# A change to a kernel

A Trainium2 kernel in raw Bass. Each change is traced through the code before it is run; then its result is given, and at the end why.

## The inputs

From the reference program:

~~~python
D_MODEL = 2048
BATCH = 1
SEQ = 256
DEPTH = 1
MIX_WIDTH = D_MODEL
POOL_WIDTH = MIX_WIDTH // 2
RWKV_WIDTH = MIX_WIDTH - POOL_WIDTH
POOL_WINDOWS = (2, 4, 8, 16)
N_POOL_GROUPS = len(POOL_WINDOWS)
POOL_GROUP = POOL_WIDTH // N_POOL_GROUPS
HEAD_SIZE = 64
N_RWKV_HEADS = RWKV_WIDTH // HEAD_SIZE
D_DECAY_LORA = 64
D_AAA_LORA = 64
D_MV_LORA = 32
D_GATE_LORA = 160
D_FF = 4 * D_MODEL
D_PLE = 256
NORM_EPS = 1e-6
GN_EPS = 64e-5
SHIFT_WIDTH = 3 * RWKV_WIDTH + D_DECAY_LORA + D_AAA_LORA + D_GATE_LORA
IN_WIDTH = POOL_WIDTH + SHIFT_WIDTH
GLA_HEADS = 4
GLA_DK = D_MODEL // 16
GLA_DV = D_MODEL // 8
GLA_GATE_RANK = 16
GLA_GATE_TAU = 16.0
GLA_CHUNK = 64
CONV_WIDTH = 4
NSA_HEADS = 8
NSA_KV_HEADS = 2
NSA_GROUP = NSA_HEADS // NSA_KV_HEADS
NSA_HEAD_DIM = 128
CMP_BLOCK = 32
CMP_STRIDE = 16
CMP_HIDDEN = 128
SEL_BLOCK = 64
SEL_TOPK = 16
WINDOW = 512
Q_BLOCK = 128
D_FF_2 = -(-8 * D_MODEL // (3 * 256)) * 256
EPS = 1e-6
NEG = -1e30
GLA_QK = GLA_HEADS * GLA_DK
def setup_inputs(seed=0):
    out = dict(first_inputs(seed))
    for name, value in second_inputs(seed + 1).items():
        if name != "x":
            out[name + "_2"] = value
    return out
def setup_inputs(seed=0):
    import zlib
    import numpy as np
    out = dict(_drawn_inputs(seed))
    spreads = {}
    factors = {'attn_norm': 3.089,
     'k_k': 6.054,
     'gn_g': 6.863,
     'gn_b': 6.575,
     'mlp_norm': 2.685,
     'ple_norm': 174.383,
     'attn_norm_g_2': 4.241,
     'gla_gate_w2_2': 3.24,
     'gla_gate_b_2': 64.0,
     'gla_norm_g_2': 6.719,
     'nsa_q_norm_g_2': 8.0,
     'nsa_kc_norm_g_2': 200.0,
     'nsa_ks_norm_g_2': 26.646,
     'nsa_kw_norm_g_2': 23.585,
     'cmp_k_pos_2': 8.0,
     'cmp_v_pos_2': 22.983,
     'ffn_norm_g_2': 12.669}
    for name, (base, spread) in spreads.items():
        noise = np.random.default_rng([zlib.crc32(name.encode()), seed]).standard_normal(out[name].shape)
        drawn = base * np.exp(spread * noise) if base else spread * noise
        out[name] = __import__('jax').numpy.asarray(drawn.astype(out[name].dtype))
    for name, factor in factors.items():
        out[name] = (out[name] * factor).astype(out[name].dtype)
    return out
~~~

## The kernel

This version passes the check below. Parts that the changes do not touch are left out, as marked.

~~~python
from contextlib import ExitStack
import numpy as np
import concourse.bass as bass
from concourse import mybir
F32 = mybir.dt.float32
ALU = mybir.AluOpType
ACT = mybir.ActivationFunctionType
AX = mybir.AxisListType.X
P = 128
T = 256
TT = T // P
D = 2048
KT = D // P
# ... lines 14 to 27 left out
NH, KVH, DH = 8, 2, 128
GRP = NH // KVH
CB, CST = 32, 16
NB = (T - CB) // CST + 1
# ... lines 32 to 93 left out
def build(nc, inp, consts, out):
# ... lines 95 to 102 left out
    def r32(ap, early=False):
        end = ap.offset + sum((n - 1) * step for step, n in list(ap.ap)[1:])
        known = places[ap.tensor.name]
        if ap.tensor.name == "arena":
            known = known[-EARLY:] if early else known[:-EARLY]
        for c, n, t in known:
            if c <= ap.offset and end < c + n:
                return bass.AP(tensor=t, offset=ap.offset - c, ap=[[n, P]] + [list(d) for d in ap.ap][1:])
    def high_of(ap, early=False):
        return r32(ap, early).bitcast(F32)
    xs = sbuf("xs", [P, TT, D], (RW, 2048))
    actT = sbuf("actT", [P, KT, T], (0, KT * T))
# ... lines 115 to 120 left out
    HIW_AT, XH_AT, HTH_AT, HTL_AT = 16896, 12336, 0, 4144
# ... lines 122 to 128 left out
    arena = sbuf("arena", [P, NA], *R32_AT)
    PS = ctx.enter_context(nc.psum_tensor("PS", [P, 8, 512], F32))
    S = {n: ctx.enter_context(nc.semaphore(n)) for n in SIGNALS.split()}
    def con(name):
        at, n = CONST_AT[name]
        return cst[:, at:at + n]
    def col(name, i=0):
        return pcol[:, COL[name] + i:COL[name] + i + 1]
# ... lines 137 to 152 left out
    ident, tri, eye64 = con("ident"), con("tri"), con("eye64")
# ... lines 154 to 166 left out
    LO, HI = slice(0, C), slice(C, P)
# ... lines 168 to 216 left out
    RB = con("levels")[:, 0:T]
# ... lines 218 to 229 left out
    TOK = {"n2": (HTH, HTL), "n3": (HTH, HTL), "n4": (XH, actT), "n5": (XH, HTL)}
# ... lines 231 to 237 left out
    GOQ = area(HTL_AT, 16, T)
    CV = area(GC + 4096, 16, T)
    OT = area(GC + 4096, TT, RW)
    XC = [area(10288 + 992 * i, CB, 31) for i in range(2)]
    actf = actT[:, :, :].rearrange("p k t -> p (k t)")
# ... lines 243 to 258 left out
    CW2 = [area(24576 + 128 * i, P) for i in range(2)]
    PTAB = [area(24832 + 128 * i, P)[0:CB] for i in range(2)]
    HB = [area(25088 + 2 * i, 2) for i in range(2)]
    HID = [area(25092 + 30 * i, 2 * NB) for i in range(2)]
    KCMP = area(25152, 2 * NB)
    KCSQ = area(25182, 2 * NB)
    QKG = area(25212, 3)
    QRS, RSP = area(25215, TT, NH), area(25231, TT, NH)
    VCMP = area(24064, KVH, DH)[0:NB]
    PCM = area(24320, TT, NH, NB)
    PSW = [area(HIW_AT, 2, NH, P), area(XH_AT, 2, NH, T)]
    PTR = [area(8240 + 512 * i, 512) for i in range(4)]
    PTC = [area(10288 + 512 * i, 512)[0:NB] for i in range(4)]
    PT_BANKS = (2, 3, 6, 7)
    HIO = [area(at, 1024) for at in (18944, 19968, HTL_AT, HTL_AT + 1024)]
    first_sums = [PS[:, 4:6, :], PS[:, 6:8, :], PS[:, 4:6, :], PS[:, 4:6, :]]
    XH2 = HTH
    W = {n: a[0] if n not in ("final_norm", "x", "p") else a for n, a in inp.items()}
    W_final = inp["final_norm"]
    xin, xout = (a.rearrange("o (t p) d -> p (o t) d", p=P) for a in (inp["x"], out))
    def wcols(name, c0, n=CW, k0=0, nk=KT):
        return W[name].rearrange("(k p) n -> p k n", p=P)[:, k0:k0 + nk, c0:c0 + n]
    N_WAG, N_KRV, N_POOL, N_SMALL, N_OUT, N_F1, N_GATE = 0, 1, 7, 9, 10, 14, 46
    N_GLA, N_KCVC, N_KSVS, N_KWVW, N_GOQ, N_CMP, N_OUT2, N_REST2, N_F2, N_END = 50, 54, 55, 56, 57, 61, 62, 64, 66, 104
    F1_PARTS = 4
    F2_PARTS, F2_GROUPS = 3, 3
# ... lines 285 to 298 left out
    def counts(units, j):
        q = units.index(j)
# ... lines 301 to 309 left out
    def _(sp):
        def load(n, dsts, srcs, i=None, per=2):
            for h in range(2):
                if n >= 2:
                    whole = n - 2 in (N_POOL, N_POOL + 1, N_SMALL)
                    sp.wait_ge(S["w_used"], used(n - 2, i, per, 4 if whole else 2 * (h + 1)))
                sp.dma_start(dsts[h], srcs[h]).then_inc(S[f"w_loaded{2 * (n % 2) + h}"], 16)
        def k_halves(n, name, c0, nc=CW, k0=0, nk=KT // 2, i=None, per=2, step=0, k_step=0):
            w = W[name].rearrange("(k p) n -> p k n", p=P)
            dsts, srcs = [], []
            for h in range(2):
                m = nk if isinstance(nk, int) else nk[h]
                first = nk if isinstance(nk, int) else nk[0]
                ks = slice(k0 + h * first, k0 + h * first + m) if i is None or not k_step else \
                    slice(i * k_step + k0 + h * first, i * k_step + k0 + h * first + m)
                cs = slice(c0, c0 + nc) if i is None or not step else slice(i * step + c0, i * step + c0 + nc)
# ... lines 326 to 328 left out
        def column_halves(n, name, c0, i=None, per=2, step=0):
            w = W[name].rearrange("(k p) n -> p k n", p=P)
            dsts, srcs = [], []
            for h in range(2):
                at = c0 + h * CW // 2
                dsts.append(ring[:, n % 2, 4096 * h:4096 * (h + 1)].rearrange("p (k n) -> p k n", k=KT))
                srcs.append(w[:, :, slice(at, at + CW // 2) if i is None else slice(i * step + at, i * step + at + CW // 2)])
# ... lines 336 to 376 left out
        sp.wait_ge(S["w_used"], used(N_SMALL))
# ... lines 378 to 393 left out
        cw = slot(N_CMP % 2).rearrange("p k n -> p (k n)").rearrange("p (s l h) -> p s l h", s=2, l=CB)
        load(N_CMP, [cw[:, 0], cw[:, 1]], [W[f"cmp_{n}_w1_2"].rearrange("(l d) h -> d l h", d=DH) for n in ("k", "v")])
# ... lines 396 to 414 left out
    def _(pe):
# ... lines 416 to 432 left out
        def split_rows(n, g, tokens, i=None, per=2, fresh=None):
            xh, xl = tokens
            for j in range(4):
# ... lines 436 to 440 left out
                for f in range(2):
# ... lines 442 to 447 left out
                    if f:
                        mm.then_inc(S["w_used"], 1)
# ... lines 450 to 463 left out
        def split_tokens(n, out, xh, xl, i=None, per=2, units=UNITS[4], ready=None, after=None):
            for q, j in enumerate(units):
# ... lines 466 to 474 left out
                mm.then_inc(S["w_used"], counts(units, j))
# ... lines 476 to 505 left out
        rows_out(0, half(0)[0:32, 2, :], 32, f0=2 * P).then_inc(S["w_used"], 4)
        def split_kr(n):
            pe.wait_ge(S["z_copied"], n)
            for j in range(4):
# ... lines 510 to 519 left out
                mm.then_inc(S["w_used"], 1)
        def krv(n):
            loaded(n)
            pe.wait_ge(S["z_copied"], n)
            chunk_rows(n, n % 2).then_inc(S["w_used"], 4)
# ... lines 525 to 564 left out
        def pool_tile(q, half):
# ... lines 566 to 576 left out
            if half:
                mm.then_inc(S["w_used"], 1)
# ... lines 579 to 667 left out
        mm.then_inc(S["w_used"], 2)
# ... lines 669 to 674 left out
        mm.then_inc(S["w_used"], 2)
# ... lines 676 to 687 left out
        for i in range(F1_PARTS):
# ... lines 689 to 700 left out
            for g in range(4):
# ... lines 702 to 705 left out
                if i == F1_PARTS - 1 and g == 1:
                    pe.wait_ge(S["side_copied"], 1)
# ... lines 708 to 734 left out
        def half_unit(n, q):
# ... lines 736 to 748 left out
            mm.then_inc(S["w_used" if e else "half_used"], 1)
        for n in range(N_KCVC, N_GOQ):
# ... lines 751 to 753 left out
            if n == N_KSVS:
                pe.wait_ge(S["w_low"], NARROW)
                for k in range(KT):
                    mm = three(PS[0:SWM, 4, 0:T], (SWH[:, k, :], SW[:, k, :]), (XH[:, k, :], actT[:, k, :]),
# ... lines 758 to 767 left out
        def gla_scores(n):
            lhs, rhs = (CV[:, 4:8, :], CV[:, 0:4, :]) if n == 0 else (WD[(n - 1) % 2],) * 2
            if n == 0:
                pe.wait_ge(S["silu_qk"], 1)
                pe.wait_ge(S["lb_in"], 1)
                pe.wait_ge(S["side_copied"], 4)
# ... lines 774 to 783 left out
        def gate_query(c, *units, between=None):
            n = N_GOQ + c
            for j in units:
                if j == 0:
                    pe.wait_ge(S["groups_read"], 10 + c)
                    pe.wait_ge(S["side_copied"], min(c + 2, 3))
# ... lines 790 to 832 left out
        for i in range(2):
            mm = pe.matmul(PS[:, 4 + i, :], con("ones"), KSQ[:, 2 * i:2 * i + 2, :].rearrange("p a b -> p (a b)"),
                           start=True, stop=True)
        mm.then_inc(S["k_sums"], 1)
        pe.wait_ge(S["nsq_ready"], 2)
        for t in range(TT):
            for h in range(NH):
                mm = pe.matmul(PS[:, 6, t * NH + h:t * NH + h + 1], QSQ[:, h, t * P:(t + 1) * P], con("ones")[:, 0:1],
                               start=True, stop=True)
        mm.then_inc(S["k_sums"], 1)
# ... lines 843 to 854 left out
        cw = slot(N_CMP % 2).rearrange("p k n -> p (k n)").rearrange("p (s l h) -> p s l h", s=2, l=CB)
        def compress(i, ls):
            for l in ls:
                mm = pe.matmul(PS[:, 3, i * 31:(i + 1) * 31], cw[:, i, l, :], XC[i][:, l, :], start=(l == 0), stop=(l == CB - 1))
            return mm
        pe.wait_ge(S["pos_loaded"], 64)
        pe.wait_ge(S["groups_read"], 14)
        for i in range(2):
            mm = pe.transpose(PS[:, 2, i * CB:(i + 1) * CB], PTAB[i], ident[0:CB, 0:CB])
# ... lines 864 to 868 left out
        pe.wait_ge(S["side_copied"], 6)
        for f in (2, 3):
            gate_query(3, f, between=lambda q: compress(0, range(8 * (q - 4), 8 * (q - 3))))
            scan_step(f - 1)
        def scores(t, s):
            nk = (t + 1) * P
            for h in range(NH):
                u = (t * 2 + s) * NH + h
                if u >= 3:
                    pe.wait_ge(S["sc_read"], u - 2)
                pe.matmul(PS[:, u % 3, 0:nk], GOQ[:, 8 + h, t * P:(t + 1) * P], NK[:, 4 + 2 * s + h // GRP, 0:nk],
                          start=True, stop=True).then_inc(S["sc_ready"], 1)
        def block_scores(t):
            for h in range(NH):
                mm = pe.matmul(PS[:, 3, h * NB:(h + 1) * NB], GOQ[:, 8 + h, t * P:(t + 1) * P],
                               KCMP[:, h // GRP * NB:(h // GRP + 1) * NB], start=True, stop=True)
            mm.then_inc(S["cs_ready"], 1)
        pe.wait_ge(S["groups_read"], 15)
        pe.wait_ge(S["nk_ready"], 2)
# ... lines 888 to 895 stand in the diff
            pe.wait_ge(S["on_ready"], t + 1)
            for m in range(8):
# ... lines 898 to 919 stand in the diff
                        x, tok = 2 * (q % 4) + k, slice(t * P, (t + 1) * P)
# ... lines 921 to 934 stand in the diff
            o = PS[:, kv, :]
            def turned(q):
                (s, kt), g = parts[q], g0 + q
                if g >= 4:
                    pe.wait_ge(S["pt_copied"], g - 3)
                pe.wait_ge(S["prob_ready"], t * 3 + s + 1)
                for j in range(GRP):
                    h, dst = kv * GRP + j, PS[:, PT_BANKS[g % 4], j * P:(j + 1) * P]
                    if s == 2:
                        mm = pe.transpose(dst[0:NB], PCM[:, t, h, :], ident)
# ... lines 945 to 949 left out
            first_half(meanwhile)
            if t:
                pe.wait_ge(S["att_out"], kv + 1)
            for q, (s, kt) in enumerate(parts):
                g = g0 + q
                pe.wait_ge(S["pt_copied"], g + 1)
                if s == 2:
                    mm = pe.matmul(o, VCMP[:, kv, :], PTC[g % 4], start=False, stop=True)
                else:
                    mm = pe.matmul(o, VSW[:, s, kt, kv * DH:(kv + 1) * DH], PTR[g % 4], start=(q == 0), stop=False)
# ... lines 960 to 967 left out
        first_half(10, 11)
        attention(1, 0, 12)
        attention(1, 1, 13)
        first_half(14, 15)
        pe.wait_ge(S["att_out"], TT * KVH)
        for c in range(4):
# ... lines 974 to 976 left out
            for j in (2 * (c % 2), 2 * (c % 2) + 1):
                pe.wait_ge(S["w_low"], split_count(n, j))
                wh, wl = (a.rearrange("p (k n) -> p k n", k=4) for a in (HIW[j], unit_at(n % 2, j)))
                for k in range(4):
                    for t in range(TT):
                        x, tok = 8 + j % 2 * 4 + k, slice(t * P, (t + 1) * P)
                        mm = three(pair[c % 2][:, t, :], (XH2[:, x, tok], actT[:, x, tok]), (wh[:, k, :], wl[:, k, :]),
                                   x == 8, x == KT - 1)
                mm.then_inc(S["w_used"], 1)
                if j % 2 == 0 and c:
                    turn("n5", c - 1)
        def ffn2_part(n, groups, silus, sums, i=None, per=F2_N):
# ... lines 989 to 1004 left out
            for g in range(4):
# ... lines 1006 to 1009 left out
                split_tokens(n + 2 * groups + g, pair[g % 2], lambda k: HTH[:, k, :], lambda k: actT[:, k, :], i, per, units,
# ... lines 1011 to 1015 left out
    def _(act):
# ... lines 1017 to 1021 left out
        def copy(dst, src, scale=1.0):
            return act.activation(dst, src, ACT.Copy, scale=scale)
# ... lines 1024 to 1038 left out
        def tokens_high(p, gain, c):
            banks = 2 if p == "n4" else 4
            for j in (2 * c, 2 * c + 1):
                act.wait_ge(S["norm_turned"], KT // 2 * NORMS[p] + j + 1)
                for q in range(2):
                    k = 2 * j + q
                    by = gain4[:, k:k + 1] if p == "n4" else col(gain, k)
                    ins = copy(r32(TOK[p][0][:, k, :]), PS[:, 8 - banks + j % banks, q * T:(q + 1) * T], by)
# ... lines 1047 to 1050 left out
        def high(n, js, i=None, per=2, units=UNITS[4], free=False):
            for j in js:
# ... lines 1053 to 1055 left out
                if not free:
                    act.wait_ge(S["w_used"], used(n - 1, i, per, j + 1))
                copy(r32(HIW[j]), unit_at(n % 2, j)).then_inc(S["w_high"], counts(units, j))
# ... lines 1059 to 1064 left out
        copy(pcol[:], PS[:, 0, 0:2 * P]).then_inc(S["z_copied"], 1)
# ... lines 1066 to 1074 left out
        for h in range(2):
            copy(r32(XH1[:, 8 * h:8 * h + 8, :], True), actT[:, 8 * h:8 * h + 8, :]).then_inc(S["x1_high"], 1)
        def high1(n, *js):
            for j in js:
                if j % 2 == 0:
                    act.wait_ge(S[f"w_loaded{2 * (n % 2) + j // 2}"], 16 * (n // 2 + 1))
                if n > N_KRV or j >= 2:
                    act.wait_ge(S["w_used"], 4 * n + j - 1)
                copy(r32(HIW1[j % 2], True), unit_at(n % 2, j)).then_inc(S["in_high"], 1)
        high1(1, 0, 1)
        act.wait_ge(S["w_used"], used(N_WAG))
        copy(Z[:, 24:26, 1:ZW], half(0)[:, 0:2, :])
        copy(Z[0:32, 26, 1:ZW], half(0)[0:32, 2, :]).then_inc(S["z_copied"], 1)
# ... lines 1088 to 1091 left out
        def z_out(n):
            act.wait_ge(S["w_used"], used(n))
# ... lines 1094 to 1119 left out
        link(act.activation(tmp2, lw, ACT.Exp, scale=KAPPA))
        act.activation(lw, lw, ACT.Exp, scale=-KAPPA).then_inc(S["head_acts"], 1)
# ... lines 1122 to 1127 left out
        copy(kk.rearrange("p m t -> p (m t)"), banks4).then_inc(S["head_acts"], 1)
        z_out(6)
        for g in range(2 * (NCH - 1)):
            c, m0 = g // 2, g % 2 * 4
            act.wait_ge(S["bk_turned"], g + 1)
            copy(BKtok(c)[:, m0:m0 + 4, :], PS[:, 4 + g % 4, :].rearrange("p (m j) -> p m j", m=4)).then_inc(S["bk_copied"], 1)
        def pool_in(q):
            act.wait_ge(S["w_used"], used(N_POOL + q // 4, unit=q % 4 + 1))
            copy(ZP[:, q, 16:PW], PS[:, pool_bank(q), 0:T]).then_inc(S["z_copied"], 1)
        pool_in(0)
        pool_in(1)
        for g in range(4):
            act.wait_ge(S["d_turned"], g + 1)
            copy(Di[:, 2 * g:2 * g + 2].rearrange("p m c j -> p (m c j)"), PS[:, g, :]).then_inc(S["d_ready"], 1)
# ... lines 1142 to 1149 left out
        for c in range(NCH):
            act.wait_ge(S["u_ready"], c + 1)
            copy(UV(c)[LO, :, 0, :], PS[LO, 1, :].rearrange("p (m i) -> p m i", m=HM)).then_inc(S["u_placed0"], 1)
            if c < 3:
                pool_in(5 + c)
            if c < NCH - 1:
                act.wait_ge(S["sd_ready"], c + 1)
                copy(UV(c + 1)[LO, :, 0, :], SD[(c + 1) % 2][LO]).then_inc(S["s_placed0"], 1)
# ... lines 1158 to 1167 left out
        act.wait_ge(S["w_used"], used(N_SMALL, unit=2))
        for m in range(HM):
            copy(actT[:, m, :], PS[:, m // 2, m % 2 * T:(m % 2 + 1) * T], col("pool_scale", m)).then_inc(S["pool_out"], 1)
        act.wait_ge(S["pool_out"], HM)
        def mixer_high(h):
            copy(r32(XH[:, 8 * h:8 * h + 8, :]), actT[:, 8 * h:8 * h + 8, :]).then_inc(S["mixed_high"], 1)
        mixer_high(0)
        act.wait_ge(S["w_used"], used(N_SMALL))
        copy(GT.rearrange("p m t -> p (m t)"), banks4).then_inc(S["gate_copied"], 1)
# ... lines 1177 to 1183 left out
        for i in range(F1_PARTS):
            for c in range(8):
# ... lines 1186 to 1190 left out
                if i == F1_PARTS - 1:
                    if c == 0:
                        act.wait_ge(S["side_turned"], 2)
                        copy(pT.rearrange("p k t -> p (k t)"), PS[:, 4, :]).then_inc(S["side_copied"], 1)
# ... lines 1195 to 1197 left out
                if c < 4:
                    act.wait_ge(S["w_used"], used(n, i, 8))
                    act.activation(by_half(RQ[c % 2]), out_rows(c % 2), ACT.Relu).then_inc(S["ffn1_relu"], 1)
        for c in range(4):
# ... lines 1202 to 1209 left out
            act.wait_ge(S["w_used"], used(n))
# ... lines 1211 to 1215 left out
        def high_half(n, *qs):
            for q in qs:
                if q % 4 == 0:
                    act.wait_ge(S[f"w_loaded{2 * (n % 2) + q // 4}"], 16 * (n // 2 + 1))
                if n == N_KCVC and q < 4:
                    act.wait_ge(S["w_used"], used(n - 1, unit=q // 2 + 1))
                elif q % 2:
                    act.wait_ge(S["w_used"], 4 * n + (q - 4) // 2 + 1)
                else:
                    act.wait_ge(S["half_used"], 4 * (n - N_KCVC) + (q - 4) // 2 + 1)
                copy(r32(HIH[q % 4]), half_at(n % 2, q)).then_inc(S["w_high"], 1)
# ... lines 1227 to 1239 left out
        def values_out(n):
            act.wait_ge(S["groups_read"], 10 + n - N_KSVS)
            for t in range(TT):
                ins = copy(VSW[:, n - N_KSVS, t], pair[n % 2][:, t, T:2 * T], rs_n4[:, t:t + 1])
            ins.then_inc(S["side_copied"], 1)
# ... lines 1245 to 1252 left out
        act.wait_ge(S["w_used"], used(N_GLA + 3))
        copy(r32(SWH), SW).then_inc(S["w_high"], 1)
# ... lines 1255 to 1266 left out
        link(act.activation(Q1, Q1, ACT.Exp, scale=-1.0))
# ... lines 1268 to 1270 left out
        act.activation(gates.rearrange("p t j -> p (t j)"), PS[:, 5, 0:48], ACT.Sigmoid).then_inc(S["side_copied"], 1)
# ... lines 1272 to 1277 left out
        act.activation(Q1, LB, ACT.Exp, scale=1 / GTAU)
        act.activation(K4, K4, ACT.Exp, scale=1 / GTAU)
# ... lines 1280 to 1295 left out
        def v_copy(t):
            act.wait_ge(S["gv_turned"], t + 1)
            copy(VTOK[:, t, :], PS[:, 4 + 2 * t:6 + 2 * t, :].rearrange("p b n -> p (b n)")).then_inc(S["gkv_copied"], 1)
        def o_copy(t):
            act.wait_ge(S["go_ready"], 2 * t + 2)
            copy(OT[:, t, :], PS[:, 4:6, :].rearrange("p b n -> p (b n)")).then_inc(S["o_copied"], 1)
        act.wait_ge(S["gk_turned"], 1)
        copy(KTOK.rearrange("p t h d -> p (t h d)"), PS[:, 6:8, :].rearrange("p b n -> p (b n)")).then_inc(S["gkv_copied"], 1)
# ... lines 1304 to 1308 left out
        for i in range(2):
            copy(XC[i][:, :, 30:31], PS[:, 2, i * CB:(i + 1) * CB].unsqueeze(2)).then_inc(S["side_copied"], 1)
        act.wait_ge(S["nk_ready"], 2)
        o_copy(0)
        def o_root(t):
            act.wait_ge(S["gn_var"], TT + t + 1)
            act.activation(small[:, 32:36], small[:, 28:32], ACT.Sqrt).then_inc(S["gn_root"], 1)
        def high_first(*qs):
            for q in qs:
                n, j = N_OUT2 + q // 8, q % 8 // 2
                if q % 4 == 0:
                    act.wait_ge(S[f"w_loaded{2 * (n % 2) + j // 2}"], 16 * (n // 2 + 1))
# ... lines 1321 to 1327 stand in the diff
                    act.wait_ge(S["half_used"], 4 * (N_CMP - N_KCVC) + (q - 4) // 2 + 1)
                copy(r32(HIO[q % 4]), half_at(n % 2, q % 8)).then_inc(S["w_high"], 1)
        def exps(t, *kinds):
            for s in kinds:
                act.wait_ge(S["max_ready"], t * 3 + s + 1)
                for h in range(NH):
                    a = PCM[:, t, h, :] if s == 2 else PSW[t][:, s, h, :]
                    ins = act.activation(a, a, ACT.Exp, bias=MX[:, t, s, h:h + 1], accum_out=SM[:, t, s, h:h + 1])
                ins.then_inc(S["exp_done"], 1)
        def attention_high(t, kv):
            k = 8 + kv * GRP
            copy(r32(XH2[:, k:k + GRP, t * P:(t + 1) * P]), PS[:, kv, :].rearrange("p (h t) -> p h t", h=GRP))\
                .then_inc(S["att_high"], 1)
        act.wait_ge(S["groups_read"], 15)
# ... lines 1342 to 1365 stand in the diff
        high_first(9, 10, 11)
        for kv in range(KVH):
            act.wait_ge(S["pt_used"], 3 * (kv + 1))
            attention_high(0, kv)
        high_first(12, 13)
        g = 3 * KVH
        for kv in range(KVH):
            for s, kt in [(s, kt) for s in range(2) for kt in range(TT)] + [(2, 0)]:
                act.wait_ge(S["pt_ready"], g + 1)
                act.wait_ge(S["pt_used"], g - 3)
                if s == 2:
                    ins = copy(PTC[g % 4], PS[0:NB, PT_BANKS[g % 4], :])
                else:
                    ins = copy(PTR[g % 4], PS[:, PT_BANKS[g % 4], :])
                ins.then_inc(S["pt_copied"], 1)
                g += 1
            high_first(14 + kv)
            if kv:
                high(N_REST2, (0,), free=True)
            act.wait_ge(S["pt_used"], g)
            attention_high(1, kv)
        act.wait_ge(S["w_used"], used(N_OUT2 + 1, unit=3))
# ... lines 1388 to 1413 left out
    def _(v):
# ... lines 1415 to 1438 left out
        def tokens_low(p, gain, c):
            banks = 2 if p == "n4" else 4
            th, tl = TOK[p]
            for j in (2 * c, 2 * c + 1):
                v.wait_ge(S["x_high"], XSPLIT[p] + j + 1)
                for q in range(2):
                    k = 2 * j + q
                    by = gain4[:, k:k + 1] if p == "n4" else col(gain, k)
                    ins = v.scalar_tensor_tensor(r32(tl[:, k, :]), PS[:, 8 - banks + j % banks, q * T:(q + 1) * T], by,
                                                 high_of(th[:, k, :]), ALU.mult, ALU.subtract)
                ins.then_inc(S["x_low"], 1)
        def low(n, js, i=None, per=2, units=UNITS[4]):
            for j in js:
                v.wait_ge(S["w_high"], split_count(n, j, i, per) + (counts(units, j) - 1))
                u = unit_at(n % 2, j)
                v.tensor_tensor(r32(u), u, high_of(HIW[j]), ALU.subtract).then_inc(S["w_low"], counts(units, j))
        def add_out(w, g, at, by=None):
            v.wait_ge(S["w_used"], w)
# ... lines 1457 to 1462 left out
        def columns(c):
            return slice(CW * c, CW * (c + 1))
# ... lines 1465 to 1473 left out
        for j in range(0, KT // 2, 2):
            v.wait_ge(S["norm_turned"], j + 1)
            for q in range(2):
                k = 2 * j + q
                ins = v.tensor_scalar(actT[:, k, :], PS[:, 4 + j % 4, q * T:(q + 1) * T], col("attn_norm", k), None, ALU.mult)
            ins.then_inc(S["n1_dve"], 1)
        for h in range(2):
            v.wait_ge(S["x1_high"], h + 1)
            x = slice(8 * h, 8 * h + 8)
            v.tensor_tensor(r32(XL1[h], True), actT[:, x, :], high_of(XH1[:, x, :], True), ALU.subtract).then_inc(S["x1_low"], 1)
        def low1(n, *js):
            for j in js:
                v.wait_ge(S["in_high"], 4 * (n - N_KRV) + j + 1)
                u = unit_at(n % 2, j)
                v.tensor_tensor(r32(u), u, high_of(HIW1[j % 2], True), ALU.subtract).then_inc(S["in_low"], 1)
# ... lines 1489 to 1492 left out
        v.tensor_tensor(DIF[:, 0:2, :], Z[:, 24:26, 0:T], Z[:, 24:26, 1:ZW], ALU.subtract)
        link(v.tensor_tensor(DIF[0:32, 2, :], Z[0:32, 26, 0:T], Z[0:32, 26, 1:ZW], ALU.subtract))
# ... lines 1495 to 1499 left out
        def shift(q, dif):
            link(v.tensor_tensor(dif, Z[:, 8 * q:8 * q + 8, 0:T], Z[:, 8 * q:8 * q + 8, 1:ZW], ALU.subtract))
# ... lines 1502 to 1620 left out
        def mixer_low(h):
            v.wait_ge(S["mixed_high"], h + 1)
            x = actT[:, 8 * h:8 * h + 8, :]
            v.tensor_tensor(r32(x), x, high_of(XH[:, 8 * h:8 * h + 8, :]), ALU.subtract).then_inc(S["sum_step"], 1)
# ... lines 1625 to 1633 left out
        v.tensor_tensor(actT[:, 8:16, :], actT[:, 8:16, :], GT, ALU.mult).then_inc(S["mixed"], 1)
# ... lines 1635 to 1643 left out
        for i in range(F1_PARTS):
            for c in range(8):
# ... lines 1646 to 1658 left out
                if 1 <= c <= 4:
                    v.wait_ge(S["ffn1_high"], i * 4 + c)
                    tiles = slice(4 * (c - 1), 4 * c)
                    v.tensor_tensor(r32(actT[:, tiles]), RQ[(c - 1) % 2], high_of(XH[:, tiles]), ALU.subtract).then_inc(S["ffn1_low"], 1)
# ... lines 1663 to 1684 left out
        def low_half(n, *qs):
            for q in qs:
                v.wait_ge(S["w_high"], half_count(n, q))
                u = half_at(n % 2, q)
                v.tensor_tensor(r32(u), u, high_of(HIH[q % 4]), ALU.subtract).then_inc(S["w_low"], 1)
# ... lines 1690 to 1700 left out
        def group_out(c):
            n = N_GLA + c
            v.wait_ge(S["w_used"], used(n))
# ... lines 1704 to 1733 left out
        def keys_out(n):
            v.wait_ge(S["w_used"], used(n))
# ... lines 1736 to 1743 left out
        def level_diffs(*levels):
            for n in levels:
# ... lines 1746 to 1749 left out
                v.tensor_tensor(halves(WD[n % 2], w, 1), halves(LB, w, 1), ref, ALU.subtract).then_inc(S["level_diff"], 1)
# ... lines 1751 to 1768 left out
        def gate_query(c):
            v.wait_ge(S["w_used"], used(N_GOQ + c))
            if c == 2:
                v.wait_ge(S["k_sums"], 2)
            m = 4 * (c + 2) % 16
            times_rows(by_half(GOQ[:, m:m + 4, :]), out_rows((N_GOQ + c) % 2)).then_inc(S["groups_read"], 1)
# ... lines 1775 to 1788 left out
        v.tensor_tensor(r32(SW), SW, high_of(SWH), ALU.subtract).then_inc(S["w_low"], 1)
# ... lines 1790 to 1801 left out
        for h in range(GH):
            ins = v.tensor_scalar(LB[:, h, :], PS[:, 6 + h // 2, h % 2 * T:(h % 2 + 1) * T], col("gla_gate_b_2", h), None, ALU.add)
# ... lines 1804 to 1806 left out
        link(v.scalar_tensor_tensor(LB, LB, 0.0, Q1, ALU.min, ALU.subtract))
        for h in range(GH):
            ins = v.tensor_tensor_scan(LB[:, h, :], con("keep"), LB[:, h, :], 0.0, ALU.mult, ALU.add)
        link(ins)
        lbf = LB.rearrange("p h (c j) -> p (h c) j", c=NCH)
        v.tensor_tensor(K4.rearrange("p h (c j) -> p (h c) j", c=NCH), along(lbf[:, :, C - 1], C), lbf, ALU.subtract)\
# ... lines 1813 to 1844 left out
        v.wait_ge(S["k_sums"], 1)
        for i in range(2):
            ins = v.tensor_scalar(RK[:, i], PS[:, 4 + i, :], 1.0 / DH, EPS, ALU.mult, ALU.add)
        ins.then_inc(S["k_var"], 1)
        v.wait_ge(S["k_sums"], 2)
        v.tensor_scalar(QRS.rearrange("p t h -> p (t h)"), PS[:, 6, 0:TT * NH], 1.0 / DH, EPS, ALU.mult, ALU.add)\
# ... lines 1851 to 1866 left out
        link(v.tensor_scalar(QRS, QRS, DH ** -0.5, None, ALU.mult))
# ... lines 1868 to 1874 left out
        def low_first(*qs):
            for q in qs:
                n = N_OUT2 + q // 8
                v.wait_ge(S["w_high"], half_count(n, q % 8))
                u = half_at(n % 2, q % 8)
                v.tensor_tensor(r32(u), u, high_of(HIO[q % 4]), ALU.subtract).then_inc(S["w_low"], 1)
        def add_first(c):
            v.wait_ge(S["w_used"], 4 * N_OUT2 + 2 * c + 2)
# ... lines 1883 to 1895 left out
        def scores_out(t, s):
            nk = (t + 1) * P
            for h in range(NH):
                u = (t * 2 + s) * NH + h
                v.wait_ge(S["sc_ready"], u + 1)
                v.scalar_tensor_tensor(PSW[t][:, s, h, :], PS[:, u % 3, 0:nk], QRS[:, t, h:h + 1],
                                       con("causal")[:, 2 * P - nk:2 * P] if t else con("causal")[:, P:2 * P],
                                       ALU.mult, ALU.add).then_inc(S["sc_read"], 1)
        def block_scores_out(t):
            v.wait_ge(S["cs_ready"], t + 1)
            v.tensor_tensor(PCM[:, t], PS[:, 3, 0:NH * NB].rearrange("p (h n) -> p h n", h=NH), along(QRS[:, t, :], NB), ALU.mult)\
                .then_inc(S["cs_read"], 1)
            v.wait_ge(S["cs_read"], t + 1)
            link(v.tensor_tensor(PCM[:, t], PCM[:, t], over(con("cmpbias")[:, t * NB:(t + 1) * NB], NH), ALU.add))
        def maxima(t, *kinds):
            for s in kinds:
                if s < 2:
                    v.wait_ge(S["sc_read"], (t * 2 + s + 1) * NH)
                link(v.tensor_reduce(MX[:, t, s, :], PCM[:, t] if s == 2 else PSW[t][:, s], AX, ALU.max))
                v.tensor_scalar(MX[:, t, s, :], MX[:, t, s, :], -1.0, None, ALU.mult).then_inc(S["max_ready"], 1)
        def probs(t, s):
            a = PCM[:, t] if s == 2 else PSW[t][:, s]
            v.wait_ge(S["exp_done"], t * 3 + s + 1)
            link(v.reciprocal(WT[:, t, s, :], SM[:, t, s, :]))
            gate = gates[:, t, :].rearrange("p (h j) -> p j h", j=3)[:, (s + 1) % 3, :]
            link(v.tensor_tensor(WT[:, t, s, :], WT[:, t, s, :], gate, ALU.mult))
            if s == 2:
                link(v.tensor_tensor(a, a, over(con("cmpseen")[:, t * NB:(t + 1) * NB], NH), ALU.mult))
            v.tensor_tensor(a, a, along(WT[:, t, s, :], a.shape[2]), ALU.mult).then_inc(S["prob_ready"], 1)
        def turned_out(g):
            v.wait_ge(S["pt_ready"], g + 1)
            if g >= 4:
                v.wait_ge(S["pt_used"], g - 3)
            if g % 3 == 2:
                ins = v.tensor_copy(PTC[g % 4], PS[0:NB, PT_BANKS[g % 4], :])
            else:
                ins = v.tensor_copy(PTR[g % 4], PS[:, PT_BANKS[g % 4], :])
            ins.then_inc(S["pt_copied"], 1)
        def attention_low(t, kv):
            v.wait_ge(S["att_high"], t * KVH + kv + 1)
# ... lines 1936 to 1976 stand in the diff
        probs(1, 0)
        add_first(1)
        for g in range(3):
            turned_out(g)
        low_first(9)
        probs(1, 1)
        for g in range(3, 6):
            turned_out(g)
        low_first(10, 11)
        probs(1, 2)
        for kv in range(KVH):
            attention_low(0, kv)
        low_first(12, 13)
        add_first(2)
        for kv in range(KVH):
            low_first(14 + kv)
            if kv:
                low(N_REST2, (0,))
            attention_low(1, kv)
# ... lines 1996 to 2006 left out
        def ffn2_part(n0, groups, muls, i=None, last=False):
# ... lines 2008 to 2010 left out
            for c, (units, after) in enumerate(zip(plan, plan[1:])):
# ... lines 2012 to 2017 left out
                if c % 2 == 0 and 2 <= c <= 2 * groups:
                    m = c // 2 - 1
                    v.wait_ge(S["ffn2_high"], at(muls + m + 1))
                    tiles = slice(4 * m, 4 * m + 4)
                    v.tensor_tensor(r32(actT[:, tiles]), RQ[1], high_of(HTH[:, tiles]), ALU.subtract).then_inc(S["ffn2_low"], 1)
                if not (last and c == len(plan) - 2):
                    low(n + 1, after[:-1], i, F2_N, after)
                if c < 2 * groups and c % 2 == 0:
                    if i == c == 0:
                        copy_rows(2)
                    v.wait_ge(S["w_used"], used(n, i, F2_N))
                    times_rows(by_half(RQ[0]), out_rows(0)).then_inc(S["ffn2_scaled"], 1)
                elif c < 2 * groups:
                    v.wait_ge(S["w_used"], used(n, i, F2_N))
# ... lines 2032 to 2040 left out
    def _(pool):
# ... lines 2042 to 2049 left out
        pool.wait_ge(S["w_used"], used(N_KRV + 3))
# ... lines 2051 to 2058 left out
        for m in range(HM):
            ins = pool.tensor_scalar(bonus[:, m, :], bonus[:, m, :], col("gn_b", m), None, ALU.add)
        ins.then_inc(S["bonus_done"], 1)
        for m in range(HM):
# ... lines 2063 to 2069 left out
            pool.tensor_tensor(src[:, 16:32], src[:, 16:32], con("invcnt")[:, 16 * g:16 * g + 16], ALU.mult)
            link(pool.tensor_scalar(src[:, 32:PW], src[:, 32:PW], 0.5 ** (g + 1), None, ALU.mult))
            link(pool.tensor_tensor(ZP[:, m, 16:PW], src[:, 16:PW], ZP[:, m, 16:PW], ALU.subtract))
# ... lines 2073 to 2076 left out
        for i in range(F1_PARTS):
            for c in range(4):
                pool.wait_ge(S["ffn1_relu"], i * 4 + (c + 1))
                r = RQ[c % 2]
                pool.tensor_tensor(r32(XH[:, 4 * c:4 * c + 4]), r, r, ALU.mult)
# ... lines 2082 to 2091 left out
        pool.wait_ge(S["w_used"], used(N_GLA - 1))
# ... lines 2093 to 2103 left out
        pool.tensor_tensor(QSQ, GOQ[:, 8:16, :], GOQ[:, 8:16, :], ALU.mult).then_inc(S["nsq_ready"], 1)
        pool.wait_ge(S["gsc_summed"], len(GLA_HALF))
        for i, n in enumerate(("k", "v")):
            pool.dma_start(PTAB[i], W[f"cmp_{n}_pos_2"]).then_inc(S["pos_loaded"], 16)
            pool.dma_start(CW2[i], W[f"cmp_{n}_w2_2"]).then_inc(S["pos_loaded"], 16)
        pool.wait_ge(S["gv_turned"], 2)
        for i in range(2):
            for kv in range(KVH):
# ... lines 2112 to 2116 left out
        for i in range(F2_PARTS):
            for m in range(F2_GROUPS):
                pool.wait_ge(S["ffn2_mul"], i * F2_GROUPS + (m + 1))
                pool.tensor_tensor(r32(HTH[:, 4 * m:4 * m + 4]), RQ[1], one, ALU.mult).then_inc(S["ffn2_high"], 1)
        for m in range(F2_LAST):
            pool.wait_ge(S["ffn2_mul"], F2_PARTS * F2_GROUPS + m + 1)
            pool.tensor_tensor(r32(HTH[:, 4 * m:4 * m + 4]), RQ[1], one, ALU.mult).then_inc(S["ffn2_high"], 1)
# ... lines 2124 to 2145 left out
~~~

## The check

Each version is built for the chip and then run in the instruction-level simulator with its race detector on. The run must end, and the outputs must be finite and agree with the reference within bounds. A version can fail by a data race, a semaphore race, a deadlock, NaN or inf, wrong values, a read of memory that it has not written, or a refusal by the build. The simulator fills memory that was never written with NaN and refuses most reads of bytes that still belong to an earlier tile.

## Change 1, to the kernel above

~~~diff
--- before.py
+++ after.py
@@ -888,8 +888,8 @@
         pe.wait_ge(S["side_copied"], 6)
         scores(0, 0)
         scan_step(NCH - 1)
+        compress(1, range(CB // 2))
         scores(0, 1)
-        compress(1, range(CB)).then_inc(S["w_used"], 4)
         pe.wait_ge(S["o_copied"], 2)
         pe.wait_ge(S["gs_step"], GH * (NCH - 1))
         for t in range(TT):
@@ -898,22 +898,17 @@
                 at = m % 2 * T + t * P
                 mm = pe.transpose(PS[:, 4 + m // 2, at:at + P], OT[:, t, m * P:(m + 1) * P], ident)
         mm.then_inc(S["on_turned"], 1)
-        scores(1, 0)
-        pe.wait_ge(S["hid_ready"], 2)
-        pe.matmul(PS[:, 3, 0:2 * NB], CW2[0], HID[0], start=True, stop=True)
-        for kv in range(KVH):
-            mm = pe.matmul(PS[0:NB, 3, P + kv * DH:P + (kv + 1) * DH], HID[1][:, kv * NB:(kv + 1) * NB], CW2[1], start=True, stop=True)
-        mm.then_inc(S["cmp_ready"], 1)
-        scores(1, 1)
-        pe.wait_ge(S["kc_squared"], 1)
-        pe.wait_ge(S["side_copied"], 7)
-        pe.matmul(PS[:, 3, 480:480 + 2 * NB], con("ones"), KCSQ, start=True, stop=True).then_inc(S["k_sums"], 1)
+        compress(1, range(CB // 2, CB)).then_inc(S["w_used"], 4)
         def first_half(*qs):
             for q in qs:
                 n, j, e, c = N_OUT2 + q // 8, q % 8 // 2, q % 2, q // 4
                 if q % 4 == 0 and c >= 2:
                     pe.wait_ge(S["sum_step"], SUM["first2"] + 2 * c - 3)
                 pe.wait_ge(S["w_low"], half_count(n, q % 8))
+                if q < 4:
+                    pe.wait_ge(S["gla_low"], q + 1)
+                if q == 0:
+                    pe.wait_ge(S["on_read"], 4)
                 wh, wl = (a.rearrange("p (k n) -> p k n", k=2) for a in (HIO[q % 4], half_at(n % 2, q % 8)))
                 for k in range(2):
                     for t in range(TT):
@@ -921,14 +916,25 @@
                         mm = three(first_sums[c][:, t, :], (XH2[:, x, tok], actT[:, x, tok]), (wh[:, k, :], wl[:, k, :]),
                                    x == 0, x == 7)
                 mm.then_inc(S["w_used" if e else "half_used"], 1)
-        pe.wait_ge(S["gla_low"], 1)
         first_half(0)
+        scores(1, 0)
+        pe.wait_ge(S["hid_ready"], 2)
+        pe.matmul(PS[:, 3, 0:2 * NB], CW2[0], HID[0], start=True, stop=True)
+        for kv in range(KVH):
+            mm = pe.matmul(PS[0:NB, 3, P + kv * DH:P + (kv + 1) * DH], HID[1][:, kv * NB:(kv + 1) * NB], CW2[1], start=True, stop=True)
+        mm.then_inc(S["cmp_ready"], 1)
+        first_half(1, 2)
+        scores(1, 1)
+        pe.wait_ge(S["kc_squared"], 1)
+        pe.wait_ge(S["side_copied"], 7)
+        pe.matmul(PS[:, 3, 480:480 + 2 * NB], con("ones"), KCSQ, start=True, stop=True).then_inc(S["k_sums"], 1)
+        first_half(3, 4)
         pe.wait_ge(S["nk_ready"], 3)
         block_scores(0)
-        first_half(1)
+        first_half(5)
         pe.wait_ge(S["cs_read"], 1)
         block_scores(1)
-        first_half(2, 3, 4, 5, 6, 7)
+        first_half(6, 7)
         PARTS = [[(s, kt) for s in range(2) for kt in range(t + 1)] + [(2, 0)] for t in range(TT)]
         def attention(t, kv, meanwhile):
             parts, g0 = PARTS[t], kv * len(PARTS[t]) + t * KVH * len(PARTS[0])
@@ -1321,7 +1327,7 @@
                 if q < 2:
                     act.wait_ge(S["w_used"], used(N_GOQ + 3))
                 elif q < 4:
-                    act.wait_ge(S["on_read"], 1)
+                    act.wait_ge(S["on_read"], 4)
                 elif q % 2:
                     act.wait_ge(S["w_used"], 4 * N_OUT2 + (q - 4) // 2 + 1)
                 else:
@@ -1342,24 +1348,27 @@
         act.activation(GOQ[:, 0:8, :], GOQ[:, 0:8, :], ACT.Silu).then_inc(S["gout_ready"], 1)
         o_root(0)
         o_copy(1)
+        o_root(1)
         high_first(0, 1)
-        o_root(1)
-        exps(0, 0, 1)
+        exps(0, 0)
+        for i in range(4):
+            act.wait_ge(S["on_read"], i + 1)
+            copy(r32(XH2[:, 2 * i:2 * i + 2, :]), actT[:, 2 * i:2 * i + 2, :]).then_inc(S["gla_high"], 1)
+        high_first(2)
+        exps(0, 1)
         act.wait_ge(S["w_used"], used(N_CMP))
         for i in range(2):
             link(copy(HB[i][:, 0:1], PS[:, 3, i * 31 + 30:i * 31 + 31]))
             act.activation(HID[i], PS[:, 3, i * 31:i * 31 + 30], ACT.Silu, bias=HB[i][:, 0:1]).then_inc(S["hid_ready"], 1)
-        act.wait_ge(S["on_read"], 1)
-        copy(r32(XH2[:, 0:8, :]), actT[:, 0:8, :]).then_inc(S["gla_high"], 1)
+        high_first(3)
         act.wait_ge(S["cmp_ready"], 1)
         copy(VCMP.rearrange("p v d -> p (v d)"), PS[0:NB, 3, P:P + KVH * DH]).then_inc(S["side_copied"], 1)
-        high_first(2, 3)
+        high_first(4)
         act.wait_ge(S["k_var"], 3)
         act.activation(KCSQ, KCSQ, ACT.Sqrt).then_inc(S["k_root"], 1)
-        high_first(4)
+        exps(1, 0)
+        high_first(5, 6)
         exps(0, 2)
-        high_first(5, 6)
-        exps(1, 0)
         high_first(7, 8)
         exps(1, 1)
         exps(1, 2)
@@ -1936,41 +1945,52 @@
             k = 8 + kv * GRP
             v.tensor_tensor(r32(actT[:, k:k + GRP, t * P:(t + 1) * P]), PS[:, kv, :].rearrange("p (h t) -> p h t", h=GRP),
                             high_of(XH2[:, k:k + GRP, t * P:(t + 1) * P]), ALU.subtract).then_inc(S["att_out"], 1)
+        scores_out(0, 0)
         o_norm(0)
-        scores_out(0, 0)
         o_norm(1)
         scores_out(0, 1)
         maxima(0, 0, 1)
         low_first(0, 1)
+        def mixed_out(i):
+            for m in (2 * i, 2 * i + 1):
+                ins = v.scalar_tensor_tensor(actT[:, m, :], PS[:, 4 + m // 2, m % 2 * T:(m % 2 + 1) * T],
+                                             col("gla_norm_g_2", m % 2), GOQ[:, m, :], ALU.mult, ALU.mult)
+            ins.then_inc(S["on_read"], 1)
+        def mixed_low(i):
+            v.wait_ge(S["gla_high"], i + 1)
+            x = slice(2 * i, 2 * i + 2)
+            v.tensor_tensor(r32(actT[:, x, :]), actT[:, x, :], high_of(XH2[:, x, :]), ALU.subtract).then_inc(S["gla_low"], 1)
         v.wait_ge(S["on_turned"], 1)
         v.wait_ge(S["gout_ready"], 1)
-        for m in range(8):
-            ins = v.scalar_tensor_tensor(actT[:, m, :], PS[:, 4 + m // 2, m % 2 * T:(m % 2 + 1) * T], col("gla_norm_g_2", m % 2),
-                                         GOQ[:, m, :], ALU.mult, ALU.mult)
-        ins.then_inc(S["on_read"], 1)
+        mixed_out(0)
+        mixed_out(1)
+        mixed_out(2)
+        mixed_low(0)
+        mixed_out(3)
+        for i in range(1, 4):
+            mixed_low(i)
         scores_out(1, 0)
-        v.wait_ge(S["gla_high"], 1)
-        v.tensor_tensor(r32(actT[:, 0:8, :]), actT[:, 0:8, :], high_of(XH2[:, 0:8, :]), ALU.subtract).then_inc(S["gla_low"], 1)
+        low_first(2)
         v.wait_ge(S["side_copied"], 7)
         link(v.tensor_copy(KCMP, PS[:, 3, 0:2 * NB]))
         v.tensor_tensor(KCSQ, KCMP, KCMP, ALU.mult).then_inc(S["kc_squared"], 1)
+        low_first(3)
+        maxima(1, 0)
         scores_out(1, 1)
         v.wait_ge(S["k_sums"], 3)
         v.tensor_scalar(KCSQ, PS[:, 3, 480:480 + 2 * NB], 1.0 / DH, EPS, ALU.mult, ALU.add).then_inc(S["k_var"], 1)
-        low_first(2, 3)
+        low_first(4)
         v.wait_ge(S["k_root"], 3)
         link(v.reciprocal(KCSQ, KCSQ))
         v.scalar_tensor_tensor(KCMP, KCMP, QKG[:, 0:1], KCSQ, ALU.mult, ALU.mult).then_inc(S["nk_ready"], 1)
         block_scores_out(0)
         maxima(0, 2)
-        low_first(4)
-        maxima(1, 0)
+        low_first(5)
         block_scores_out(1)
-        low_first(5)
+        low_first(6)
         maxima(1, 1, 2)
         probs(0, 0)
         probs(0, 1)
-        low_first(6)
         probs(0, 2)
         add_first(0)
         low_first(7, 8)
~~~

### Trace

1. The diff, hunk by hunk.
 - PE: `compress(1, ...)` splits into l 0..15 before `scores(0, 1)` and l 16..31 after the `OT` transposes (bank 3, `XC[1]`, `w_used` +4).
 - PE: `first_half` gains waits on `gla_low` q+1 and `on_read` 4. Its calls are interleaved with `scores(1, 0)`, the CW2 matmuls, `scores(1, 1)` and the norm sum (banks 0-2, 3, 4-7).
 - ACT `high_first`: q 2 and 3 wait `on_read` 4.
 - ACT main order: `o_root(1)` comes earlier, `exps(0, 0)` and `exps(0, 1)` are separate, there are four `gla_high` copies, and `exps(1, 0)` comes before `exps(0, 2)`.
 - DVE: `scores_out(0, 0)` comes before `o_norm(0)`. The work is cut into `mixed_out`/`mixed_low` (four `on_read`, four `gla_low`). `maxima(1, 0)` comes before `maxima(0, 2)`, and the `low_first` calls move.

2. Split `compress(1)`. The first matmul, l=0, has start=True on bank 3 columns 31..61 and the last, l=31, has stop. Do any starts hit bank 3 in between? `scores(0, 1)` uses `u % 3`, so banks 0..2, and the transposes use banks 4..7. By the Trainium skill's PSUM page, a start clears bits only in its own bank. Group 0 (columns 0..30) was finished in the `gate_query` loop. The group survives.

3. Could something overwrite `XC[1]` (11280..12272) or slot 1 before l=31? `PTC` overlaps from 10288 up, but it is written only after `pt_ready`, from transposes later on PE. The load into slot 1 is gated by `w_used` of unit 61, which is the +4 after l=31. HIO[2] at 4144 and XH2 at 0..2048 do not touch them. Closed by the order and the addresses.

4. `on_read` and HIO[2], HIO[3]. GOQ starts at 4144, so GOQ[0:8] spans 4144..6192, exactly HIO[2] and HIO[3]. `mixed_out(3)` is the fourth increment, and `high_first` for q=2 waits 4. All GOQ[0:8] reads precede the overwrite.

5. PE banks 4..7. `first_half(0)` starts a group in banks 4 and 5, which `mixed_out(0)` and `mixed_out(1)` read. `on_read` 4 is awaited at q=0 and also covers banks 6 and 7 for q=4. Tokens: q=1 reads tiles 2,3 and waits `gla_low` 2; q=3 reads 6,7 and waits 4; q=4 reads 0,1 again. ACT copy i waits `on_read` i+1 and `mixed_low(i)` waits `gla_high` i+1, so the DVE in-place subtraction follows its own earlier write through the ACT increment.

6. Is there a deadlock around `mixed_low(0)`? It needs `gla_high` 1, from ACT after `exps(0, 0)` (max_ready 1, given by `maxima(0, 0, 1)`) and `on_read` 1. DVE then reaches `mixed_out(3)`. PE's `first_half(0)` needs w_low, gla_low 1 and on_read 4, all earlier on DVE than `scores_out(1, 0)`. `hid_ready` needs ACT to pass `high_first(2)`, `exps(0, 1)` and `used(N_CMP)`=248, the last given before `first_half(0)`. No cycle.

7. Middle part. PE `first_half(1, 2)` needs `low_first(2)`, which DVE runs before waiting `side_copied` 7; that 7 comes from ACT after `cmp_ready`, already issued by PE. `scores(1, 1)` at u=27 waits `sc_read` 25, from `scores_out(1, 1)`, whose predecessors are `low_first(3)` (`high_first(3)` precedes `cmp_ready` on ACT) and `maxima(1, 0)`. `high_first(4)` waits `half_used` 29, from `first_half(0)`. `high_first(5)` waits w_used 249, from `first_half(1)`. In bank 3 the ACT read of VCMP precedes the DVE read through `side_copied` 7, and `kc_squared` precedes the next PE write. All can progress.

8. `max_ready` under the new order. DVE increments: (0,0)→1, (0,1)→2, (1,0)→3, (0,2)→4, (1,1)→5, (1,2)→6. ACT waits t*3+s+1. `exps(1, 0)` waits 4, which holds after both (1,0) and (0,2). `exps(0, 2)` waits only 3, a value `maxima(1, 0)` alone supplies; is it early? On ACT it stands after `exps(1, 0)`, which already waited for 4. Closed by that order. The wait for 4 does not block: `maxima(0, 2)` needs `block_scores(0)`, which follows `first_half(3, 4)` with their lows done.

9. `exp_done` under the new order. ACT gives (0,0)→1, (0,1)→2, (1,0)→3, (0,2)→4, (1,1)→5, (1,2)→6. DVE `probs(t, s)` executes `v.wait_ge(S["exp_done"], t * 3 + s + 1)`. For `probs(0, 2)` the value is 3, and 3 is reached when `exps(1, 0)` finishes. What it needs, `exps(0, 2)`, gives 4. In the old order (0,2) was third, so the formula matched.

10. Does another wait order it? DVE after `maxima(0, 2)`: `low_first(5)`, `block_scores_out(1)`, `low_first(6)`, `maxima(1, 1, 2)`, `probs(0, 0)`, `probs(0, 1)`, `probs(0, 2)`. ACT: `exps(1, 0)`, `high_first(5, 6)`, `exps(0, 2)`, `high_first(7, 8)`. The latest ACT event that DVE has awaited is the `w_high` increment of q=6, which stands before `exps(0, 2)`. `low_first(7, 8)` would imply it, but comes after `probs(0, 2)`. `block_scores_out(1)` depends on PE `block_scores(1)`, after `first_half(5)`, which knows ACT only up to q=5. PE `first_half(6)` adds nothing either.

11. The bytes: ACT writes `PCM[:, 0, h, :]` and, by `accum_out`, `SM[:, 0, 2, h]`. DVE's `reciprocal` reads `SM[:, 0, 2, :]`, and `probs(0, 2)` then rewrites `PCM[:, 0]`. Read against write and write against write, with no order. The Trainium skill's overview calls engines independent processors, synchronised only through semaphores. `probs(1, 0)` waits 4 and is safe by ACT order; (1,1) and (1,2) match.

12. Weighing. Splits, banks and progress close. The fault is the shared `exp_done` count after `exps(1, 0)` overtook `exps(0, 2)`. DVE's `maxima(1, 1, 2)` and two earlier `probs` may give ACT time enough, so values may come out right, but no edge exists on any schedule. Both increments of `exp_done` come from ACT in order, so the report expected is one on data in `SM` or `PCM`, ahead of any value check.

Verdict before the run: it fails with a data race (chance of passing: 4 in 100).

### Result

The version failed with a data race.

~~~text
RaceCondition: Single-core race (core 0)
READ(arena) without proper synchronization with prior op WRITE(arena) which is Activation instruction #525, but this READ is only synchronized with Activation instructions through #524.
Prior Instruction I-18883 : ACT Activation wait:S[max_ready]>=3 out=[dt.float32@arena_set+24320:[[26560, 128], [1, 15]], dt.float32@arena_set+16800:[[26560, 128], [1, 1]]] in=[dt.float32@arena_set+24320:[[26560, 128], [1, 15]], dt.float32@arena_set+16752:[[26560, 128], [1, 1]], 1, 0] func=ActivationFunctionType.Exp 
Current Instruction I-20900 : DVE Reciprocal wait:S[exp_done]>=3 out=[dt.float32@arena_set+16848:[[26560, 128], [1, 8]]] in=[dt.float32@arena_set+16800:[[26560, 128], [1, 8]]]  update:S[dve_step]++1
~~~

## Trying a fix

Step 9 found this: the message's DVE Reciprocal waits `exp_done` 3, while its ACT Exp into `SM` is the fourth batch. `exps(0, 2)` also waits one short on `max_ready`, covered only by step 8's order. Both formulas need 4 for (0, 2), keeping the new order.

~~~diff
--- before.py
+++ after.py
@@ -1336,5 +1336,5 @@
         def exps(t, *kinds):
             for s in kinds:
-                act.wait_ge(S["max_ready"], t * 3 + s + 1)
+                act.wait_ge(S["max_ready"], max(t * 3 + s + 1, 2 * s))
                 for h in range(NH):
                     a = PCM[:, t, h, :] if s == 2 else PSW[t][:, s, h, :]
@@ -1925,5 +1925,5 @@
         def probs(t, s):
             a = PCM[:, t] if s == 2 else PSW[t][:, s]
-            v.wait_ge(S["exp_done"], t * 3 + s + 1)
+            v.wait_ge(S["exp_done"], max(t * 3 + s + 1, 2 * s))
             link(v.reciprocal(WT[:, t, s, :], SM[:, t, s, :]))
             gate = gates[:, t, :].rearrange("p (h j) -> p j h", j=3)[:, (s + 1) % 3, :]
~~~

Only (0, 2) changes, from 3 to 4; the other five values stay. The fourth `exp_done` follows `exps(0, 2)`, whose needs, `max_ready` 4 and `high_first(5, 6)`, rest on DVE and PE work ahead of `probs(0, 2)`, so no cycle arises. The remaining risk is a second race in the reordered `first_half` and bank traffic, partly in left-out lines, which the first stop could have hidden. Chance of passing: 86 in 100.

The patched version passed the check.

The run confirms that `exp_done` 4 in `probs(0, 2)` closes the race; the patched version was not run on a chip. This cures the fault and keeps the new order. The `max_ready` hunk is not proven, as no run tested it alone; it adds no order, because `exps(1, 0)` already waited for 4. That wait is the other place to mend: 3 would do, so possible overlap with `maxima(0, 2)` is given up.

## Why change 1 failed

The deciding rule is that a wait on a counting semaphore whose increments are all equal, as the +1s of `exp_done` are, for less than the total of its increments stands for an operation only through the order in which the increments arrive. It comes from the code's counts, with the Trainium skill's overview on engines running in parallel. Before the change `exps(0, 2)` was third on ACT, so `t * 3 + s + 1` named its own increment. A chip has the same missing order and could read stale sums; whether its timing would show it is not run.

The trace in hindsight. The forecast before the first run was right, and by the true cause. Step 9 decided it, step 10 excluded other edges, and step 11 named the bytes. Step 2's remark that group 0 "was finished in the gate_query loop" rests partly on left-out lines of `gate_query`, and the claims on `used` in steps 3 and 6 rest on its definition, which is left out too. The patched version keeps the split `compress`, the four `mixed_out` steps and the interleaved `first_half` calls, so the simulator accepts those closings. For the chip that settles nothing.

To carry over. When a change reorders the operations that increment one counting semaphore, recount which increment each wait value now stands for, above all where the value comes from a formula on loop indices such as `t * 3 + s + 1`.
